# A change to a kernel

A Trainium2 kernel in raw Bass. Each change is traced through the code before it is run; then its result is given, and at the end why.

## The inputs

From the reference program:

~~~python
D_MODEL = 1024
BATCH = 1
SEQ = 256
DEPTH = 2
CHUNK = 64
N_MEM = 256
D_MIX = D_MODEL
D_GLA = D_MIX // 2
D_SGU = D_MIX - D_GLA
GLA_HEADS = 4
D_QK = D_GLA // 2
GLA_DK = D_QK // GLA_HEADS
GLA_DV = D_GLA // GLA_HEADS
GATE_RANK = 16
GATE_TEMP = 16.0
SGU_GROUPS = 4
SGU_BLOCK = 128
SGU_CH = D_SGU // SGU_GROUPS
XATTN_HEADS = 4
XATTN_DH = D_MODEL // XATTN_HEADS
N_EXPERTS = 16
N_EXPERT_GROUPS = 4
EXPERTS_PER_GROUP = N_EXPERTS // N_EXPERT_GROUPS
TOP_K = 2
D_EXPERT = D_MODEL // 2
DN_ALPHA = (2.0 * DEPTH) ** 0.25
DN_BETA = (8.0 * DEPTH) ** -0.25
LN_EPS = 1e-5
RMS_EPS = 1e-6
D_IN = 2 * D_QK + 2 * D_GLA + GATE_RANK + 2 * D_SGU
DEPTH_2 = 1
F32 = jnp.float32
EPS = 1e-6
PLE_DIM = 256
A_HEADS = 8
A_HEAD_DIM = 64
A_WIDTH = A_HEADS * A_HEAD_DIM
MOBA_BLOCK = 256
MOBA_TOPK = 3
MOBA_QCHUNK = 16
SSD_D_INNER = D_MODEL
SSD_HEAD_DIM = 64
SSD_HEADS = SSD_D_INNER // SSD_HEAD_DIM
SSD_GROUPS = 2
SSD_D_STATE = 128
SSD_CONV = 4
SSD_CHUNK = 256
MOE_GROUPS = 4
OFF_Q = 0
def setup_inputs(seed=0):
    out = dict(first_inputs(seed))
    for name, value in second_inputs(seed + 1).items():
        if name != "x":
            out[name + "_2"] = value
    return out
def setup_inputs(seed=0):
    import zlib
    import numpy as np
    out = dict(_drawn_inputs(seed))
    spreads = {}
    factors = {'d_skip_2': 5.133,
     'ssd_norm_g_2': 3.056,
     'ffn_norm_g_2': 2.682,
     'b_rg_2': 4.382,
     'b_re_2': 8.0,
     'final_norm_g_2': 2.857}
    for name, (base, spread) in spreads.items():
        noise = np.random.default_rng([zlib.crc32(name.encode()), seed]).standard_normal(out[name].shape)
        drawn = base * np.exp(spread * noise) if base else spread * noise
        out[name] = jnp.asarray(drawn.astype(out[name].dtype))
    for name, factor in factors.items():
        out[name] = (out[name] * factor).astype(out[name].dtype)
    return out
~~~

## The kernel

This version passes the check below. Parts that the changes do not touch are left out, as marked.

~~~python
from contextlib import ExitStack
import concourse.bass as bass
from concourse import mybir
F32 = mybir.dt.float32
F32R = mybir.dt.float32r
ACT = mybir.ActivationFunctionType
ALU = mybir.AluOpType
AX = mybir.AxisListType.X
P = 128
CHUNK_COLS = 2048
RAW = 4
UNIT = 1024
SPLIT = 6
HEAD = 3
TAIL = 3
SLOTS = 4
# ... lines 17 to 20 left out
    def link(self, ins):
        self.n += 1
        ins.then_inc(self.sem, 1)
        self.eng.wait_ge(self.sem, self.n)
def build(nc, a, out):
    DEPTH, D = a["w_in"].shape[0], a["w_in"].shape[1]
    T = a["x"].shape[1]
    TT = T // P
    KC = D // P
    NE, FF = a["w_gate"].shape[1], a["w_gate"].shape[3]
# ... lines 31 to 36 left out
    DK, DV = DQK // GH, DGLA // GH
    LCH = 64
    SG = a["w_s"].shape[1]
    XH = 4
    XD = D // XH
    ALPHA = (2.0 * DEPTH) ** 0.25
    LN_EPS, RMS_EPS = 1e-5, 1e-6
    GATE_TEMP = 16.0
    AH, AD = 8, 64
    SH = a["a_log_2"].shape[1]
# ... lines 47 to 52 left out
    PLE = a["p_2"].shape[3]
# ... lines 54 to 62 left out
    def cols(w, c0, j):
        return w.rearrange("(c p) n -> p c n", p=P)[:, 4 * j:4 * j + 4, c0:c0 + 512]
    def rows(w, j):
        return w.rearrange("(c p) n -> p c n", p=P)[:, 2 * j:2 * j + 2, :]
# ... lines 67 to 71 left out
    job = {}
    turns = [0] * SLOTS
    next_slot = 0
    moe_at = []
    def plan_job(*names):
        nonlocal next_slot
        for name in names:
# ... lines 79 to 87 stand in the diff
            if k == 2 * len(sources) - 1:
                last_of_job[n_units] = names[-1]
            else:
                plain += 1
            n_units += 1
    T_SLOT, G_SLOT, U_SLOT, Y0_SLOT = 0, 1, 2, 3
    H_SLOT, Y_SLOT, SUM_SLOTS = 0, 1, (2, 3)
    OWN = P // 2
# ... lines 96 to 110 stand in the diff
        return UNITS * e + 16 if e < NE - 1 else UNITS * e + 8
    def plan_moe(gate, up, down):
# ... lines 113 to 126 left out
        next_slot = 0
    for l in range(DEPTH):
        L = f"{l}."
        plan_job(L + "xT0", L + "xT1")
        w = a["w_in"][l]
        for name, c0, small in (("qk", O_Q, ("aT", "z")), ("v", O_V, ("memT0", "memT1", "wsT", "decay", "qT")),
                                ("vs", O_VS, ("kv0", "kv1")), ("u", O_U, ("mix_sgu", "o0", "o1")), ("r", O_R, ())):
            plan_dense([cols(w, c0, j) for j in range(2)], L + name)
# ... lines 135 to 152 stand in the diff
    HB = 4
    columns = {"q": O_Q2, "k": O_K2, "v": O_V2} | {f"xb{b}": O_XB2 + 512 * b for b in range(XB_BLOCKS)}
    columns |= {f"{g}{b}": c0 + 512 * b for g, c0 in (("z", O_Z2), ("ga", O_GA2), ("gb", O_GB2)) for b in range(2)}
    between = {"q": ("dtT", "dt"), "v": ("s0",), "xb0": ("pT0", "s1"), "xb1": ("oT0", "pT1", "s2"), "xb2": ("oT1", "pT2", "s3"),
               "z0": ("oT2", "pT3", "cs"), "z1": ("oT3", "csT", "cb", "xs0", "xs1"), "ga0": ("csb0",), "ga1": ("y0", "csb1"),
               "gb0": ("y1", "csb2"), "gb1": ("y2", "csb3")}
# ... lines 159 to 176 stand in the diff
    plan_dense([rows(a["w_ple_gate_2"][0], j) for j in range(4)], "2.pg0", "2.pg1")
# ... lines 178 to 185 left out
    for n in range(N_UNITS // 2):
        since = n - moe_at[expert_loads[n]][0] // 2 if n in expert_loads else 0
        slot = min(range(RAW + (since >= 4) + (since >= 8)), key=lambda k: newest[k])
# ... lines 189 to 194 left out
    with ExitStack() as ctx:
        def sb(name, shape, dt=F32):
            return ctx.enter_context(nc.sbuf_tensor(name, shape, dt))
        def sem(name):
            return ctx.enter_context(nc.semaphore(name))
# ... lines 200 to 207 left out
        W1, W2, W3 = (sb(f"work{i}", [P, 2048]) for i in range(1, 4))
        with ExitStack() as dense_only:
            GA, GB = (dense_only.enter_context(nc.sbuf_tensor(f"gate_{k}", [P, 2048], F32)) for k in "ab")
            XB = dense_only.enter_context(nc.sbuf_tensor("xbc", [P, CB * T], F32))
            W0 = dense_only.enter_context(nc.sbuf_tensor("work0", [P, 2048], F32))
# ... lines 213 to 217 left out
        norm_p = sb("norm_params", [P, 2, D])
# ... lines 219 to 227 left out
        bias = sb("bias", [P, 16 + 20 + 3 * SH])
# ... lines 229 to 236 left out
        ps = ctx.enter_context(nc.psum_tensor("ps", [P, 2 * SLOTS, 512], F32))
# ... lines 238 to 242 left out
        names = """ident_ready small_loaded narrow_loaded norm_loaded rank_loaded mixp_loaded mem_loaded rows_loaded p_loaded
            consts_ready narrow_high narrow_ready act_chain dve_chain pool_chain turned_high normed
# ... lines 245 to 251 stand in the diff
         gate_silu, hid_ready, hid_turned, hid_high, hid_low, y_added) = (
# ... lines 253 to 256 left out
        def slot_ps(name):
            s = job[name][0]
            return ps[:, 2 * s:2 * s + 2, :].rearrange("p b n -> p (b n)")
# ... lines 260 to 262 left out
        def wait_full(eng, name):
            slot, turn = job[name]
            eng.wait_ge(filled[slot], turn + 1)
        def wait_released(eng, name):
            slot, turn = job[name]
            eng.wait_ge(free[slot], turn + 1)
        def frees(ins, name):
            ins.then_inc(free[job[name][0]], 1)
        def wait_unit_used(eng, n):
            if n in last_of_job:
                wait_full(eng, last_of_job[n])
            else:
                eng.wait_ge(unit_used, plain_before[n] + 1)
        def gate_used(m, e):
            return moe_at[m][0] + gate_at(e) + 3
        def up_used(m, e):
            return moe_at[m][0] + gate_at(e) + 7
# ... lines 280 to 331 left out
        summed = GA[:].rearrange("p (t n) -> p t n", t=TT)
# ... lines 333 to 338 left out
        pT = GA[:].rearrange("p (h b t) -> p h b t", h=XH, b=TT)
        silu_g = W0[:, 0:1024].rearrange("p (t n) -> p t n", t=TT)
        hid = W0[:, 1024:2048].rearrange("p (t n) -> p t n", t=TT)
        y_acc = W1[:].rearrange("p (t n) -> p t n", t=TT)
# ... lines 343 to 358 left out
        def stat(at, *shape):
            n = 1
            for k in shape:
                n *= k
            flat = st[:, at:at + n]
            if len(shape) == 1:
                return flat
            dims = " ".join("abcd"[:len(shape)])
            return flat.rearrange(f"p ({dims}) -> p {dims}", **dict(zip("abcd", shape)))
        def minus_half(*shape):
# ... lines 369 to 371 left out
            if len(shape) == 1:
# ... lines 373 to 378 stand in the diff
        v_bn, v_mv, v_rstd = stat(64, TT, SG, 6), stat(112, TT, SG, 2), stat(128, TT, SG, 1)
# ... lines 380 to 394 left out
        h_tok = W0[:].rearrange("p (t n) -> p t n", t=TT)
# ... lines 396 to 411 left out
        p_tok = norm_p[:, 1, 0:TT * PLE].rearrange("p (t n) -> p t n", t=TT)
# ... lines 413 to 417 left out
        def bcast(vec, n):
            return vec.rearrange("(a n) -> a n", a=1).to_broadcast([P, n])
        norms = [(a["ln_g"][l, k], a["ln_b"][l, k]) for l in range(DEPTH) for k in range(3)]
        norms += [(a[k][0] if k != "final_norm_g_2" else a[k], None)
# ... lines 422 to 428 stand in the diff
            for t in range(TT):
# ... lines 430 to 442 left out
        def _(pool):
            chain = Counter(pool, S["pool_chain"])
# ... lines 445 to 488 left out
            def root(v):
                nonlocal roots
                roots += 1
                pool.wait_ge(S["var_ready"], roots)
                nc.gpsimd.tensor_tensor(v, v, minus_half(*v.shape[1:]), ALU.pow).then_inc(S["rstd_ready"], 1)
            def load_norm(k):
                if k:
                    pool.wait_ge(S["normed"], TT * k)
                g, b = norms[k]
                pool.dma_start(norm_p[:, 0, :], bcast(g, D)).then_inc(S["norm_loaded"], 16)
                if b is not None:
                    pool.dma_start(norm_p[:, 1, :], bcast(b, D)).then_inc(S["norm_loaded"], 16)
# ... lines 501 to 508 left out
            for l in range(DEPTH):
                if l:
                    pool.wait_ge(S["normed"], TT * 3 * l)
                    load_layer(l)
# ... lines 513 to 523 stand in the diff
            load_norm(3 * DEPTH + 2)
# ... lines 525 to 530 left out
        def _(pe):
            n = 0
            def begin(name):
                slot, turn = job[name]
                if turn:
                    pe.wait_ge(free[slot], turn)
# ... lines 537 to 549 left out
            MAIN, AUX = (act_high, act_low), (aux_high, aux_low)
# ... lines 551 to 553 left out
            def dense_cols(name, src=MAIN, after_two=None, head=None):
# ... lines 555 to 582 left out
                for j in range(HEAD if head is not None else 0, 4):
# ... lines 584 to 591 left out
                    if j == 1 and after_two is not None:
                        after_two()
# ... lines 594 to 601 stand in the diff
                        wh, wl = weights(n, 512 * b, 512 * b + 512)
# ... lines 603 to 610 left out
                begun = 0
                if head is not None or halves is not None:
# ... lines 613 to 618 stand in the diff
                    for t in range(TT):
                        wait_released(pe, halves[0] if halves is not None else head[t])
# ... lines 621 to 625 left out
                ended = 2 * chunks - TAIL if tail else 2 * chunks
# ... lines 627 to 696 left out
            def turn_tiles(src, names, ready=None, before=0, idle=(0, 0)):
                for t, name in enumerate(names):
                    begin(name)
                    for _ in range(idle[t]):
                        pe.matmul(slot_banks(name)[:, 0, 0:T], ident[:], tri[:, 0, :], start=True, stop=True)
                    if ready is not None:
                        pe.wait_ge(ready, before + t + 1)
                    dst = slot_ps(name).rearrange("p (c s) -> p c s", s=P)
                    for c in range(KC):
                        i = pe.transpose(dst[:, c, :], src[:, t, c * P:c * P + P], ident[:])
                    full(i, name)
            def turn(src, name, width):
                C = width // P
                begin(name)
                dst = slot_ps(name).rearrange("p (c t) -> p c t", t=T)
                for c in range(C):
                    for t in range(TT):
                        i = pe.transpose(dst[:, c, t * P:t * P + P], src[:, t, c * P:c * P + P], ident[:])
                full(i, name)
# ... lines 716 to 895 left out
            def operand_ready(*names):
                for name in names:
                    wait_released(pe, name)
            pe.wait_ge(S["ident_ready"], 1)
            for l in range(DEPTH):
# ... lines 901 to 906 left out
                    turn_tiles(x, (L + "xT0", L + "xT1"), S["normed"], TT * (3 * l - 1), idle=(8, 0))
# ... lines 908 to 981 left out
                dense_cols(L + "xva", AUX, lambda: turn_tiles(x, (L + "x1T0", L + "x1T1"), S["normed"], TT * 3 * l))
# ... lines 983 to 1013 left out
                narrow(L + "router", N_R, NE, (L + "x2T0", L + "x2T1"))
# ... lines 1015 to 1021 stand in the diff
                    for par in range(2):
                        rows = slice(AD * par, AD * par + AD)
# ... lines 1024 to 1026 left out
            def weights_turned(k):
# ... lines 1028 to 1035 left out
                full(i, f"2.pT{k}")
# ... lines 1037 to 1042 stand in the diff
                    pe.matmul(dst[:, 0:T], v2[:, 0, cols_h], p2T[:, par, 0:T], start=True, stop=False)
# ... lines 1044 to 1052 left out
            def sources():
# ... lines 1054 to 1071 left out
            def decays(k):
                wait_released(pe, "2.csT")
                begin(f"2.csb{k}")
                for h in range(HB):
                    sel = ident[0:SH, HB * k + h:HB * k + h + 1].to_broadcast([SH, P])
                    i = pe.matmul(slot_ps(f"2.csb{k}")[:, h * T:h * T + T], sel, csT, start=True, stop=True)
                full(i, f"2.csb{k}")
# ... lines 1079 to 1092 left out
            dense_turned("2.q", head=("2.xT0", "2.xT1"))
# ... lines 1094 to 1100 stand in the diff
            scores(1)
# ... lines 1102 to 1109 left out
            cumulative()
# ... lines 1111 to 1119 stand in the diff
                decays(k + 1)
            operand_ready(*[f"2.oT{k}" for k in range(AH // 2)])
            dense_rows(("2.ya0", "2.ya1"), 2, AUX, after_two=lambda: scanned(3))
            turn_tiles(zs, ("2.uT0", "2.uT1"), S["normed"], TT * (3 * DEPTH + 1))
# ... lines 1124 to 1126 left out
            turn_tiles(h_tok, ("2.x1T0", "2.x1T1"), S["normed"], TT * (3 * DEPTH + 2), idle=(2, 4))
# ... lines 1128 to 1138 left out
        def _(act):
# ... lines 1140 to 1142 left out
            def split(count):
                nonlocal n
                for _ in range(count):
                    if n < N_UNITS:
                        c = n // 2
                        act.wait_ge(loaded[raw_slot[c]], 16 * raw_turn[c])
                        if n >= SPLIT:
                            wait_unit_used(act, n - SPLIT)
                        A(split_unit(n)[0], raw_unit(n), ACT.Copy).then_inc(high_ready, 1)
                    n += 1
            def turned_high(dst, names, width=4):
                for k, name in enumerate(names):
                    wait_full(act, name)
                    src = slot_ps(name)[:, 0:width * T].rearrange("p (c t) -> p c t", t=T)
                    A(dst[:, width * k:width * k + width, :], src, ACT.Copy).then_inc(S["turned_high"], 1)
            def tiles_high(dst, names, first=0):
                for t, name in enumerate(names, first):
                    wait_full(act, name)
                    A(dst[:, :, t * P:t * P + P], slot_ps(name).rearrange("p (c s) -> p c s", s=P), ACT.Copy).then_inc(S["turned_high"], 1)
            def narrow_copied(name, width):
                wait_full(act, name + "T")
                frees(A(narT[0:width], slot_ps(name + "T")[0:width, 0:T], ACT.Copy), name + "T")
# ... lines 1165 to 1170 stand in the diff
                    at_k = (P + 2 * NE) * k
                    A(turner[:, at_k:at_k + P], ident[:], ACT.Copy, scale=scale)
                act.wait_ge(S["gates_ready"], m + 1)
# ... lines 1174 to 1177 left out
                for g in range(GROUPS):
# ... lines 1179 to 1189 stand in the diff
            def packed(m, q, g, src):
                act.wait_ge(x_filled[m], GROUPS * q + g + 1)
                for_slots = own_group(q, g).rearrange("p c e h s -> p h (c e) s")
                A(for_slots, src.rearrange("p h (k s) -> p h k s", s=OWN), ACT.Copy).then_inc(x_packed[m], 1)
            def experts_all(m):
                G, TS = ps[:, 2 * G_SLOT:2 * G_SLOT + 2, :], ps[:, 2 * T_SLOT:2 * T_SLOT + 2, :]
                split(2)
                for e in range(NE):
# ... lines 1198 to 1200 left out
                    A(silu_g, G, ACT.Silu).then_inc(gate_silu[m], 1)
# ... lines 1202 to 1207 stand in the diff
                def silu(e):
                    act.wait_ge(hidden_filled[m], e + 1)
                    A(siluT, HS[:, 1, 0:FC * OWN], ACT.Silu).then_inc(silu_done[m], 1)
                def hidden(e):
# ... lines 1212 to 1214 left out
                    A(hT[:, :, 0:OWN], hidT.rearrange("p (c s) -> p c s", c=FC), ACT.Copy).then_inc(hidden_high[m], 1)
# ... lines 1216 to 1245 left out
                if m == DEPTH:
                    act.wait_ge(low_ready, last_lent_unit + 1)
                    for t, s in enumerate(SUM_SLOTS):
# ... lines 1249 to 1254 stand in the diff
                    A(x_tok[0][:, t, :], src[:, t, :], ACT.Copy).then_inc(S["tok_high"], 1)
                    A(y_acc[:, t, :], x[:, t, :], ACT.Copy, scale=scale).then_inc(S["residual_ready"], 1)
            for l in range(DEPTH):
                L = f"{l}."
                tiles_high(act_high, (L + "xT0", L + "xT1"))
# ... lines 1260 to 1293 left out
                tiles_high(act_high, (L + "yT0", L + "yT1"))
# ... lines 1295 to 1303 left out
                tiles_high(act_high, (L + "x1T0", L + "x1T1"))
# ... lines 1305 to 1312 left out
                for t in range(TT):
                    act.wait_ge(S["smax_ready"], TT * l + t + 1)
                    for h in range(XH):
                        i = A(prob[:, t, h, :], slot_ps(L + f"s{t}")[:, h * T:h * T + T], ACT.Exp, bias=neg_max[:, t, h:h + 1],
                              scale=float(XD) ** -0.5, accum_out=p_sum[:, t, h:h + 1])
# ... lines 1318 to 1320 left out
                for t in range(TT):
                    wait_full(act, L + f"pT{t}")
# ... lines 1323 to 1334 stand in the diff
                for f in range(4):
# ... lines 1336 to 1349 left out
            def decay_factors(k):
                wait_released(act, f"2.csb{k}")
                A(decay2, decay2, ACT.Exp).then_inc(S["e_ready"], 1)
# ... lines 1353 to 1386 left out
            read_out("2.z1", zs[:, :, 512:1024], ACT.Silu)
# ... lines 1388 to 1406 stand in the diff
            narrow_copied("2.router", NE + 4)
            act.wait_ge(S["router_max"], DEPTH + 1)
            A(g_prob, g_prob, ACT.Exp).then_inc(S["router_exp"], 1)
            act.wait_ge(S["arg_ready"], 1)
            A(probs, probs, ACT.Exp).then_inc(S["arg_exp"], 1)
# ... lines 1412 to 1420 left out
                A(sig[:, t, lo:hi], slot_ps(f"2.pg{t}")[:, lo:hi], ACT.Sigmoid).then_inc(S["gate_made"], 1)
            def squared(k):
                t, lo, hi = pieces[k]
                act.wait_ge(S["mixed"], k + 1)
                A(squares[:, t, lo:hi], x[:, t, lo:hi], ACT.Square, scale=float(D) ** -0.5, accum_out=final_ms[:, k:k + 1]).then_inc(S["squared"], 1)
# ... lines 1426 to 1432 left out
        def _(dve):
            V = nc.vector
            chain = Counter(dve, S["dve_chain"])
# ... lines 1436 to 1442 stand in the diff
                    if n < N_UNITS:
                        dve.wait_ge(high_ready, n + 1)
                        V.tensor_tensor(split_unit(n)[1], raw_unit(n), split_unit(n)[0].bitcast(F32), ALU.subtract).then_inc(low_ready, 1)
                    n += 1
            def turned_low(low, high, names, width=4):
                nonlocal turned
                for k, name in enumerate(names):
                    turned += 1
                    dve.wait_ge(S["turned_high"], turned)
# ... lines 1452 to 1454 left out
            def tiles_low(low, high, names, first=0):
                nonlocal turned
                for t, name in enumerate(names, first):
                    turned += 1
                    dve.wait_ge(S["turned_high"], turned)
# ... lines 1460 to 1462 left out
            def root_inverted(ins):
                nonlocal roots
                roots += 1
# ... lines 1466 to 1475 stand in the diff
                    link(V.bn_aggr(mean_var[:, t, :], bn[:, t, :, :]))
                    root_inverted(V.tensor_scalar(rstd[:, t, :], mean_var[:, t, 1:2], LN_EPS, None, ALU.add))
                split(splits)
                dve.wait_ge(S["norm_loaded"], norm_need[k])
                for t in range(TT):
# ... lines 1481 to 1519 stand in the diff
                rivals, own = (v.unsqueeze(k).to_broadcast([P, TT * 4, 4, 4]) for k in (2, 3))
# ... lines 1521 to 1550 left out
                V.scalar_tensor_tensor(groups(pick), rank, 2.0, over_e(g_first), ALU.is_lt, ALU.mult).then_inc(S["picks_ready"], 1)
                link(V.tensor_tensor(top, top, over_e(g_first), ALU.mult))
                normalised(flat(top))
                V.tensor_tensor(gates, flat(top), r_inv.to_broadcast([P, TT, NE]), ALU.mult).then_inc(S["gates_ready"], 1)
# ... lines 1555 to 1567 left out
                V.scalar_tensor_tensor(groups(pick), rank, 2.0, over_e(g_first), ALU.is_lt, ALU.mult).then_inc(S["picks_ready"], 1)
# ... lines 1569 to 1574 left out
                V.tensor_tensor(probs, probs, pick, ALU.mult).then_inc(S["arg_ready"], 1)
# ... lines 1576 to 1580 left out
                V.tensor_tensor(gates, probs, r_inv.to_broadcast([P, TT, NE]), ALU.mult).then_inc(S["gates_ready"], 1)
# ... lines 1582 to 1590 left out
                V.tensor_copy(most, most).then_inc(S["routed"], 1)
# ... lines 1592 to 1596 left out
            def routing_input_low(names, src, m):
                for t in range(TT):
                    tiles_low(act_low, act_high, names[t:t + 1], t)
# ... lines 1600 to 1616 stand in the diff
                        finished(m, [y_acc[:, t, :] for t in range(TT)], None)
# ... lines 1618 to 1632 stand in the diff
                split(TAIL)
                dve.wait_ge(S["residual_ready"], TT * (m + 1))
                flat2 = lambda b: b.rearrange("p b n -> p (b n)")
                split(2)
                for e in range(NE):
                    wait_unit_used(dve, up_used(m, e))
# ... lines 1639 to 1706 left out
                    tiles_low(act_low, act_high, (L + "xT0", L + "xT1"))
# ... lines 1708 to 1775 left out
                        i = V.scalar_tensor_tensor(ymix[:, t, DGLA + g * P:DGLA + g * P + P], slot_banks(L + "mix_sgu")[:, t, at],
                                                   b_s[l][:, g:g + 1], gelu_u[:, t, at], ALU.add, ALU.mult)
# ... lines 1778 to 1796 left out
                tiles_low(act_low, act_high, (L + "yT0", L + "yT1"))
# ... lines 1798 to 1801 left out
                tiles_low(act_low, act_high, (L + "x1T0", L + "x1T1"))
# ... lines 1803 to 1860 left out
            def decay_logs(k):
                wait_full(dve, f"2.csb{k}")
                for h in range(HB):
                    hh = HB * k + h
                    src = slot_ps(f"2.csb{k}")[:, h * T:h * T + T]
                    V.tensor_scalar(decay2[:, h, 0:T], src, cs[:, 0, hh:hh + 1], 0.0, ALU.subtract, ALU.min)
                    i = V.tensor_scalar(decay2[:, h, T:T + P], src[:, P:T], cs[:, 1, hh:hh + 1], 0.0, ALU.subtract, ALU.min)
                frees(i, f"2.csb{k}")
# ... lines 1869 to 1914 left out
                i = V.tensor_tensor(cbT[:, g, T:T + P], slot_banks("2.cb")[:, g, T:T + P], tri[:, 1, P:T], ALU.mult)
# ... lines 1916 to 1923 stand in the diff
                split(2)
# ... lines 1925 to 1930 left out
# ... lines 1931 to 1937 stand in the diff
# ... lines 1938 to 1942 left out
                i.then_inc(S["normed"], 1)
            for t in range(TT):
                wait_full(dve, f"2.ya{t}")
                if t == 0:
# ... lines 1947 to 1953 stand in the diff
# ... lines 1954 to 1956 left out
                V.tensor_tensor(ga[:, t, :], ga[:, t, :], gb[:, t, :], ALU.add).then_inc(S["m2_ready"], 1)
# ... lines 1958 to 1977 left out
                V.tensor_tensor(x[:, t, lo:hi], x[:, t, lo:hi], sig[:, t, lo:hi], ALU.add).then_inc(S["mixed"], 1)
            def scaled(k):
                t, lo, hi = pieces[k]
                V.scalar_tensor_tensor(sig[:, t, lo:hi], x[:, t, lo:hi], rstd[:, t, :], norm_p[:, 0, lo:hi], ALU.mult, ALU.mult).then_inc(S["out_ready"], 1)
# ... lines 1982 to 2007 left out
~~~

## The check

Each version is built for the chip and then run in the instruction-level simulator with its race detector on. The run must end, and the outputs must be finite and agree with the reference within bounds. A version can fail by a data race, a semaphore race, a deadlock, NaN or inf, wrong values, a read of memory that it has not written, or a refusal by the build. The simulator fills memory that was never written with NaN and refuses most reads of bytes that still belong to an earlier tile.

## Change 1, to the kernel above

~~~diff
--- before.py
+++ after.py
@@ -79,9 +79,19 @@
             job[name] = (next_slot, turns[next_slot])
             turns[next_slot] += 1
             next_slot = (next_slot + 1) % SLOTS
-    def plan_dense(sources, *names):
+    def plan_in(slots, *names):
+        nonlocal next_slot
+        for name, slot in zip(names, slots):
+            next_slot = slot
+            plan_job(name)
+    def slots_of(*names):
+        return [job[name][0] for name in names]
+    def plan_dense(sources, *names, slots=None):
         nonlocal n_units, plain
-        plan_job(*names)
+        if slots is None:
+            plan_job(*names)
+        else:
+            plan_in(slots, *names)
         stream.extend(sources)
         for k in range(2 * len(sources)):
             plain_before[n_units] = plain
@@ -96,15 +106,8 @@
     QUAD = 4
     GROUPS = KC // 2
     UNITS = 12
-    def plan_routing(L, turned_input):
-        nonlocal next_slot
-        for t in range(TT):
-            next_slot = SUM_SLOTS[TT - 1 - t]
-            plan_job(L + turned_input + str(t))
-        next_slot = H_SLOT
-        plan_job(L + "routerT", L + "router")
-        next_slot = H_SLOT
-        plan_job(L + "pos")
+    def plan_routing(L, turned_input, slots):
+        plan_in(slots, L + turned_input + "0", L + turned_input + "1", L + "routerT", L + "router", L + "pos")
     def gate_at(e):
         return UNITS * e - 4 if e else 0
     def down_at(e):
@@ -135,18 +138,21 @@
             if l == 0 and name == "vs":
                 plan_job("colc")
             plan_job(*[L + s for s in small])
-        plan_job(L + "yT0", L + "yT1")
-        plan_dense([cols(a["wk_x"][l], 0, j) for j in range(2)], L + "k0a", L + "k0b")
-        plan_dense([rows(a["w_out"][l], j) for j in range(4)], L + "h0", L + "h1")
-        plan_dense([cols(a["wk_x"][l], 512, j) for j in range(2)], L + "k1a", L + "k1b")
-        plan_job(L + "x1T0", L + "x1T1")
-        plan_dense([cols(a["wv_x"][l], 0, j) for j in range(2)], L + "xva")
-        for b in range(2):
-            plan_dense([cols(a["wq_x"][l], 512 * b, j) for j in range(2)], L + f"q{b}a", L + f"q{b}b")
-        plan_dense([cols(a["wv_x"][l], 512, j) for j in range(2)], L + "xvb")
-        plan_job(L + "s0", L + "s1", L + "pT0", L + "pT1", L + "oT0", L + "oT1")
-        plan_dense([rows(a["wo_x"][l], j) for j in range(4)], L + "xh0", L + "xh1")
-        plan_routing(L, "x2T")
+        s0, s1, s2, s3 = slots_of(L + "mix_sgu", L + "o0", L + "o1", L + "r")
+        plan_dense([cols(a["wk_x"][l], 0, j) for j in range(2)], L + "k0a", L + "k0b", slots=(s0, s1))
+        plan_in((s2, s3), L + "yT0", L + "yT1")
+        plan_dense([rows(a["w_out"][l], j) for j in range(4)], L + "h0", L + "h1", slots=(s2, s3))
+        plan_dense([cols(a["wk_x"][l], 512, j) for j in range(2)], L + "k1a", L + "k1b", slots=(s0, s1))
+        plan_dense([cols(a["wv_x"][l], 0, j) for j in range(2)], L + "xva", slots=(s2,))
+        plan_in((s3, s0), L + "x1T0", L + "x1T1")
+        for b, q_slots in enumerate(((s1, s3), (s0, s2))):
+            plan_dense([cols(a["wq_x"][l], 512 * b, j) for j in range(2)], L + f"q{b}a", L + f"q{b}b", slots=q_slots)
+        plan_dense([cols(a["wv_x"][l], 512, j) for j in range(2)], L + "xvb", slots=(s3,))
+        s_late = SUM_SLOTS[1 - SUM_SLOTS.index(s3)]
+        p_early = s0 + s2 - s_late
+        plan_in((s1, s_late, p_early, s1, s3, s_late), L + "s0", L + "s1", L + "pT0", L + "pT1", L + "oT0", L + "oT1")
+        plan_dense([rows(a["wo_x"][l], j) for j in range(4)], L + "xh0", L + "xh1", slots=(p_early, s1))
+        plan_routing(L, "x2T", (3, 2, 0, 1, 0))
         plan_moe(a["w_gate"][l], a["w_up"][l], a["w_down"][l])
     w = a["w_in_2"][0]
     plan_job("2.xT0", "2.xT1")
@@ -159,18 +165,20 @@
     for name, c0 in columns.items():
         jobs = ("a", "b") if name[0] in "qkx" else ("",)
         plan_dense([cols(w, c0, j) for j in range(2)], *[f"2.{name}{ab}" for ab in jobs])
-        if name == "ga0":
-            first_decay = next_slot
+        if name == "ga1":
+            first_scan = next_slot
             plan_job("2.pT")
-            next_slot = first_decay
+            next_slot = first_scan
         plan_job(*[f"2.{small}" for small in between.get(name, ())])
     plan_dense([rows(a["w_out_a_2"][0], j) for j in range(2)], "2.ya0", "2.ya1")
     plan_job("2.y3")
-    plan_job("2.uT0", "2.uT1")
-    plan_dense([rows(a["w_out_b_2"][0], j) for j in range(4)], "2.yb0", "2.yb1")
-    plan_job("2.mT0", "2.mT1")
-    plan_dense([rows(a["w_out_2"][0], j) for j in range(4)], "2.h0", "2.h1")
-    plan_routing("2.", "x1T")
+    products, turns_in = slots_of("2.ya0", "2.ya1"), slots_of("2.csb3", "2.y3")
+    plan_in(turns_in, "2.uT0", "2.uT1")
+    plan_dense([rows(a["w_out_b_2"][0], j) for j in range(4)], "2.yb0", "2.yb1", slots=products)
+    plan_in(turns_in, "2.mT0", "2.mT1")
+    plan_dense([rows(a["w_out_2"][0], j) for j in range(4)], "2.h0", "2.h1", slots=products)
+    plan_routing("2.", "x1T", (3, 0, 1, 0, 1))
+    assert set(turns_in) == {0, 3}
     plan_moe(a["w_gate_2"][0], a["w_up_2"][0], a["w_down_2"][0])
     plan_job("2.x2T0", "2.x2T1")
     plan_dense([a["w_ple_proj_2"][0].rearrange("(c p) n -> p c n", p=P)], "2.pp0", "2.pp1")
@@ -245,7 +253,7 @@
             soft_ready kdec_ready osq_ready vnorm_ready ymix_ready
             smax_ready exp_ready p_ready router_max router_exp moe_added
             conv_done xbc_ready dt_soft dt_ready e_ready m_ready u_ready usq_ready m2_ready
-            arg_ready arg_exp half_filled gate_made mixed squared out_ready var_ready rstd_ready stored picks_ready gates_ready routed tok_high tok_low residual_ready""".split()
+            arg_ready arg_exp mean_ready mix_loaded centre_ready ssq_ready half_filled gate_made mixed squared out_ready var_ready rstd_ready stored picks_ready gates_ready routed tok_high tok_low residual_ready""".split()
         S = {n: sem(n) for n in names}
         (picks_made, gates_high, turner_ready, x_filled, x_packed, gu_copied, hidden_filled, silu_done, hidden_done,
          hidden_high, hidden_low, slots_filled, spread_copied, gates_copied, y_high_done, y_low_done, sums_done,
@@ -373,6 +381,9 @@
                 return exponent[:, 0:n]
             dims = " ".join("abc"[:len(shape)])
             return exponent[:, 0:n].rearrange(f"p ({dims}) -> p {dims}", **dict(zip("abc", shape)))
+        neg_mean, ssq = stat(632, TT, 1), stat(634, TT, 1)
+        mix_g = GA[:, 0:D]
+        junk = GB[:].rearrange("p (t n) -> p t n", t=TT)
         bn, mean_var, rstd = stat(0, TT, 2, 6), stat(24, TT, 2), stat(28, TT, 1)
         chunk_decay = stat(32, PAIRS, NCH)
         o_ms, o_rs = stat(40, TT, GH), stat(48, TT, GH)
@@ -422,7 +433,8 @@
                   for k in ("mix_norm_g_2", "ssd_norm_g_2", "ffn_norm_g_2", "final_norm_g_2")]
         norm_need = []
         for g, b in norms:
-            norm_need.append((norm_need[-1] if norm_need else 0) + (16 if b is None else 32))
+            apart = len(norm_need) == 3 * DEPTH
+            norm_need.append((norm_need[-1] if norm_need else 0) + (0 if apart else 16 if b is None else 32))
         block = ctx.enter_context(nc.Block())
         @block.sync
         def _(sp):
@@ -513,11 +525,17 @@
                 root(v_rstd)
                 root(o_rs)
                 for k in range(3):
+                    if 3 * l + k + 1 == 3 * DEPTH:
+                        wait_unit_used(pool, up_used(l, NE - QUAD - 1))
+                        pool.dma_start(mix_g, bcast(norms[3 * DEPTH][0], D)).then_inc(S["mix_loaded"], 16)
                     for t in range(TT):
                         root(rstd[:, t, :])
-                    load_norm(3 * l + k + 1)
+                    if 3 * l + k + 1 < 3 * DEPTH:
+                        load_norm(3 * l + k + 1)
+            pool.wait_ge(S["normed"], TT * 3 * DEPTH)
             pool.dma_start(p_tok, a["p_2"][0, 0].rearrange("(t p) n -> p t n", p=P)).then_inc(S["p_loaded"], 16)
-            root(rstd)
+            for t in range(TT):
+                root(rstd[:, t, :])
             load_norm(3 * DEPTH + 1)
             for t in range(TT):
                 root(u_rs[:, t, :])
@@ -594,8 +612,9 @@
                 full(i, name)
             def dense_rows(names, chunks, src=MAIN, head=None, halves=None, tail=False, after_two=None, half_made=None):
                 nonlocal n
-                for t in range(TT):
-                    begin(names[t])
+                if head is None:
+                    for t in range(TT):
+                        begin(names[t])
                 last = 2 * chunks - 1
                 def with_high(n, k, t, banks=(0, 1)):
                     for b in banks:
@@ -613,6 +632,8 @@
                     begun = HEAD
                     for t in range(TT):
                         high_made(halves[0] if halves is not None else head[t])
+                        if head is not None:
+                            begin(names[t])
                         for k in range(HEAD):
                             unit_ready(n + k)
                             with_high(n + k, k, t)
@@ -1015,7 +1036,7 @@
                 sums_started(l)
                 places(L + "pos", l)
                 experts(l)
-            turn_tiles(h_tok, ("2.xT0", "2.xT1"), S["normed"], TT * 3 * DEPTH, idle=(26, 0))
+            turn_tiles(h_tok, ("2.xT0", "2.xT1"), S["normed"], TT * 3 * DEPTH, idle=(14, 0))
             def scores(k):
                 begin(f"2.s{k}")
                 for t in range(TT):
@@ -1037,6 +1058,7 @@
             def values_mixed(k):
                 begin(f"2.oT{k}")
                 wait_released(pe, f"2.pT{k}")
+                wait_released(pe, "2.v")
                 for par in range(2):
                     cols_h = slice((2 * k + par) * AD, (2 * k + par + 1) * AD)
                     dst = slot_banks(f"2.oT{k}")[AD * par:AD * par + AD, 0, :]
@@ -1094,7 +1116,7 @@
             narrow("2.dt", N_DT, SH)
             dense_turned("2.k")
             dense_cols("2.v")
-            operand_ready("2.qa", "2.qb", "2.ka", "2.kb", "2.v")
+            operand_ready("2.qa", "2.qb", "2.ka", "2.kb")
             scores(0)
             dense_turned("2.xb0")
             weights_turned(0)
@@ -1111,9 +1133,10 @@
             dense_cols("2.z1")
             values_mixed(3)
             sources()
+            dense_cols("2.ga0")
+            decays(0)
             pe.wait_ge(S["p_loaded"], 16)
-            dense_cols("2.ga0", after_two=lambda: turn(p_tok, "2.pT", PLE))
-            decays(0)
+            turn(p_tok, "2.pT", PLE)
             for k, name in enumerate(("2.ga1", "2.gb0", "2.gb1")):
                 dense_cols(name)
                 scanned(k)
@@ -1165,6 +1188,17 @@
             def read_out(name, dst, func=ACT.Copy, scale=1.0, width=512):
                 wait_full(act, name)
                 frees(A(dst, slot_banks(name)[:, :, 0:width], func, scale=scale), name)
+            def squared(src, t, **centre):
+                A(junk[:, t, :], src, ACT.Square, accum_out=ssq[:, t, :], **centre).then_inc(S["ssq_ready"], 1)
+            def second_of_sums(m, src, arrived):
+                if arrived is not None:
+                    act.wait_ge(arrived, 2)
+                else:
+                    act.wait_ge(y_added[m], TT * NE)
+                chain.link(A(y_acc[:, 1, :], src, ACT.Copy, accum_out=neg_mean[:, 1, :]))
+                A(neg_mean[:, 1, :], neg_mean[:, 1, :], ACT.Copy, scale=-1.0 / D).then_inc(S["mean_ready"], 1)
+                act.wait_ge(S["mean_ready"], m + 1)
+                squared(y_acc[:, 1, :], 1, bias=neg_mean[:, 1, :])
             def experts(m):
                 nonlocal n
                 for k, scale in enumerate((1.0, 0.0, 1.0)):
@@ -1179,11 +1213,11 @@
                     s = (H_SLOT, Y_SLOT)[g % 2]
                     packed(m, 0, g, ps[:, 2 * s:2 * s + 2, :])
                 act.wait_ge(S["routed"], m + 1)
-                first = n
+                first = n, chain.n
                 with act.If(act.value_load(crowded[0:1, 0:1], min_val=0, max_val=1) == 1):
                     experts_own(m)
                 assert n == moe_at[m][0] + UNITS * NE + SPLIT
-                n = first
+                n, chain.n = first
                 with act.Else():
                     experts_all(m)
                 assert n == moe_at[m][0] + UNITS * NE + SPLIT
@@ -1202,6 +1236,8 @@
                     act.wait_ge(hid_turned[m], e + 1)
                     A(aux_high[:, 0:FC, :], TS.rearrange("p b n -> p (b n)").rearrange("p (c t) -> p c t", t=T), ACT.Copy).then_inc(hid_high[m], 1)
                     split(UNITS if e < NE - 1 else 4 + SPLIT)
+                if m < DEPTH:
+                    second_of_sums(m, y_acc[:, 1, :], None)
             def experts_own(m):
                 HS, YS = (ps[:, 2 * s:2 * s + 2, :] for s in (H_SLOT, Y_SLOT))
                 flat = lambda b: b.rearrange("p b n -> p (b n)")
@@ -1249,6 +1285,8 @@
                         act.wait_ge(sums_done[m], t + 1)
                         A(x[:, t, :], flat(ps[:, 2 * s:2 * s + 2, :]), ACT.Copy).then_inc(S["moe_added"], 1)
                 split(1)
+                if m < DEPTH:
+                    second_of_sums(m, flat(ps[:, 2 * SUM_SLOTS[1]:2 * SUM_SLOTS[1] + 2, :]), sums_done[m])
             def routing_input(names, src, scale):
                 for t in range(TT):
                     tiles_high(act_high, names[t:t + 1], t)
@@ -1323,12 +1361,18 @@
                     frees(A(pT[:, :, :, t * P:t * P + P], slot_ps(L + f"pT{t}").rearrange("p (h b t) -> p h b t", h=XH, b=TT),
                             ACT.Copy), L + f"pT{t}")
                 turned_high(act_high, (L + "oT0", L + "oT1"))
-                split(8)
+                for t, units in enumerate((8 - TAIL, TAIL)):
+                    split(units)
+                    act.wait_ge(S["centre_ready"], TT * l + t + 1)
+                    squared(summed[:, t, :], t, bias=neg_mean[:, t, :])
                 routing_input((L + "x2T0", L + "x2T1"), x, ALPHA)
                 narrow_copied(L + "router", NE)
                 act.wait_ge(S["router_max"], l + 1)
                 A(probs, probs, ACT.Exp).then_inc(S["router_exp"], 1)
                 experts(l)
+            for t in range(TT):
+                act.wait_ge(S["normed"], TT * (3 * DEPTH - 1) + t + 1)
+                squared(x[:, t, :], t)
             tiles_high(act_high, ("2.xT0", "2.xT1"))
             def conv_silu(b):
                 act.wait_ge(S["conv_done"], b + 1)
@@ -1388,19 +1432,18 @@
             mixed_high(3)
             for k, (name, dst, b) in enumerate((("ga0", ga, 0), ("ga1", ga, 1), ("gb0", gb, 0), ("gb1", gb, 1))):
                 split(4)
+                read_out(f"2.{name}", dst[:, :, 512 * b:512 * b + 512], ACT.Sigmoid)
+                decay_factors(k)
                 if k == 0:
                     turned_high(p_high, ("2.pT",), PLE // P)
-                read_out(f"2.{name}", dst[:, :, 512 * b:512 * b + 512], ACT.Sigmoid)
-                decay_factors(k)
             split(2)
             for t in range(TT):
                 act.wait_ge(S["u_ready"], t + 1)
                 for g in range(SGR):
                     i = A(usq[:, t, g * 512:g * 512 + 512], zs[:, t, g * 512:g * 512 + 512], ACT.Square, accum_out=u_ms[:, t, g:g + 1])
                 i.then_inc(S["usq_ready"], 1)
-            split(2)
             tiles_high(aux_high, ("2.uT0", "2.uT1"))
-            split(8)
+            split(10)
             tiles_high(act_high, ("2.mT0", "2.mT1"))
             split(8)
             routing_input(("2.x1T0", "2.x1T1"), h_tok, 1.0)
@@ -1436,7 +1479,7 @@
             link = chain.link
             n = 0
             turned = 0
-            roots = 0
+            roots = sums_of_squares = means = centres = 0
             def split(count):
                 nonlocal n
                 for _ in range(count):
@@ -1466,10 +1509,8 @@
                 ins.then_inc(S["var_ready"], 1)
             def root_ready():
                 dve.wait_ge(S["rstd_ready"], roots)
-            def layer_norm(k, src, centred, splits=0, arrived=None):
-                for t in range(TT):
-                    if arrived is not None:
-                        dve.wait_ge(arrived, t + 1)
+            def layer_norm(k, src, centred, splits=0):
+                for t in range(TT):
                     for b in range(2):
                         i = V.bn_stats(bn[:, t, b, :], src[t][:, 512 * b:512 * b + 512])
                     link(i)
@@ -1481,39 +1522,63 @@
                     link(V.scalar_tensor_tensor(centred[:, t, :], src[t], mean_var[:, t, 0:1], norm_p[:, 0, :], ALU.subtract, ALU.mult))
                     dve.wait_ge(S["rstd_ready"], roots - TT + t + 1)
                     V.scalar_tensor_tensor(x[:, t, :], centred[:, t, :], rstd[:, t, :], norm_p[:, 1, :], ALU.mult, ALU.add).then_inc(S["normed"], 1)
+            def squares_summed(t):
+                nonlocal sums_of_squares
+                sums_of_squares += 1
+                dve.wait_ge(S["ssq_ready"], sums_of_squares)
+                root_inverted(V.tensor_scalar(rstd[:, t, :], ssq[:, t, :], 1.0 / D, LN_EPS, ALU.mult, ALU.add))
+            def scaled(t):
+                root_ready()
+                V.scalar_tensor_tensor(x[:, t, :], x[:, t, :], rstd[:, t, :], norm_p[:, 1, :], ALU.mult, ALU.add).then_inc(S["normed"], 1)
+            def norm_of_sums(k, src, arrived):
+                dve.wait_ge(S["norm_loaded"], norm_need[k])
+                if arrived is not None:
+                    dve.wait_ge(arrived, 1)
+                for b in range(2):
+                    i = V.bn_stats(bn[:, 0, b, :], src[0][:, 512 * b:512 * b + 512])
+                link(i)
+                link(V.bn_aggr(mean_var[:, 0, :], bn[:, 0, :, :]))
+                root_inverted(V.tensor_scalar(rstd[:, 0, :], mean_var[:, 0, 1:2], LN_EPS, None, ALU.add))
+                link(V.scalar_tensor_tensor(x[:, 0, :], src[0], mean_var[:, 0, 0:1], norm_p[:, 0, :], ALU.subtract, ALU.mult))
+                scaled(0)
+                nonlocal means
+                means += 1
+                dve.wait_ge(S["mean_ready"], means)
+                link(V.scalar_tensor_tensor(x[:, 1, :], y_acc[:, 1, :], neg_mean[:, 1, :], norm_p[:, 0, :], ALU.add, ALU.mult))
+                squares_summed(1)
+                scaled(1)
             def branch_normed(k, names, scale):
+                nonlocal centres
                 dve.wait_ge(S["norm_loaded"], norm_need[k])
                 for t in range(TT):
-                    add_branch_tile(names[t], t, summed, scale)
-                    for b in range(2):
-                        i = V.bn_stats(bn[:, t, b, :], summed[:, t, 512 * b:512 * b + 512])
-                    link(i)
-                    link(V.bn_aggr(mean_var[:, t, :], bn[:, t, :, :]))
-                    root_inverted(V.tensor_scalar(rstd[:, t, :], mean_var[:, t, 1:2], LN_EPS, None, ALU.add))
-                    link(V.scalar_tensor_tensor(summed[:, t, :], summed[:, t, :], mean_var[:, t, 0:1], norm_p[:, 0, :], ALU.subtract, ALU.mult))
-                    root_ready()
-                    V.scalar_tensor_tensor(x[:, t, :], summed[:, t, :], rstd[:, t, :], norm_p[:, 1, :], ALU.mult, ALU.add).then_inc(S["normed"], 1)
+                    add_branch_tile(names[t], t, summed, scale, neg_mean[:, t, :])
+                    V.tensor_scalar(neg_mean[:, t, :], neg_mean[:, t, :], -1.0 / D, None, ALU.mult).then_inc(S["centre_ready"], 1)
+                    centres += 1
+                    dve.wait_ge(S["centre_ready"], centres)
+                    link(V.scalar_tensor_tensor(x[:, t, :], summed[:, t, :], neg_mean[:, t, :], norm_p[:, 0, :], ALU.add, ALU.mult))
+                    squares_summed(t)
+                    scaled(t)
             def rms_tile(k, t, src, dst, scratch):
                 link(V.scalar_tensor_tensor(scratch[:, t, :], src[:, t, :], 1.0 / D, src[:, t, :], ALU.mult, ALU.mult, accum_out=rstd[:, t, :]))
                 root_inverted(V.tensor_scalar(rstd[:, t, :], rstd[:, t, :], RMS_EPS, None, ALU.add))
                 root_ready()
                 dve.wait_ge(S["norm_loaded"], norm_need[k])
                 V.scalar_tensor_tensor(dst[:, t, :], src[:, t, :], rstd[:, t, :], norm_p[:, 0, :], ALU.mult, ALU.mult).then_inc(S["normed"], 1)
-            def rms_norm(k, src, dst, scratch):
-                for t in range(TT):
-                    i = V.scalar_tensor_tensor(scratch[:, t, :], src[:, t, :], 1.0 / D, src[:, t, :], ALU.mult, ALU.mult, accum_out=rstd[:, t, :])
-                link(i)
-                root_inverted(V.tensor_scalar(rstd, rstd, RMS_EPS, None, ALU.add))
-                root_ready()
-                dve.wait_ge(S["norm_loaded"], norm_need[k])
-                for t in range(TT):
-                    V.scalar_tensor_tensor(dst[:, t, :], src[:, t, :], rstd[:, t, :], norm_p[:, 0, :], ALU.mult, ALU.mult).then_inc(S["normed"], 1)
+            def rms_norm(src, dst):
+                nonlocal sums_of_squares
+                dve.wait_ge(S["mix_loaded"], 16)
+                for t in range(TT):
+                    sums_of_squares += 1
+                    dve.wait_ge(S["ssq_ready"], sums_of_squares)
+                    root_inverted(V.tensor_scalar(rstd[:, t, :], ssq[:, t, :], 1.0 / D, RMS_EPS, ALU.mult, ALU.add))
+                    root_ready()
+                    V.scalar_tensor_tensor(dst[:, t, :], src[:, t, :], rstd[:, t, :], mix_g, ALU.mult, ALU.mult).then_inc(S["normed"], 1)
             def add_branch(names, dst, scale):
                 for t, name in enumerate(names):
                     add_branch_tile(name, t, dst, scale)
-            def add_branch_tile(name, t, dst, scale):
+            def add_branch_tile(name, t, dst, scale, total=None):
                 wait_full(dve, name)
-                frees(V.scalar_tensor_tensor(dst[:, t, :], x[:, t, :], scale, slot_ps(name), ALU.mult, ALU.add), name)
+                frees(V.scalar_tensor_tensor(dst[:, t, :], x[:, t, :], scale, slot_ps(name), ALU.mult, ALU.add, accum_out=total), name)
                 wait_released(dve, name)
             def ranks(v):
                 v = v.rearrange("p t g e -> p (t g) e")
@@ -1600,17 +1665,17 @@
                     dve.wait_ge(S["tok_high"], TT * m + t + 1)
                     V.tensor_tensor(x_tok[1][:, t, :], src[:, t, :], x_tok[0][:, t, :].bitcast(F32), ALU.subtract).then_inc(S["tok_low"], 1)
             def experts(m):
-                nonlocal n, turned, roots
+                nonlocal n, turned, roots, sums_of_squares, means
                 dve.wait_ge(S["routed"], m + 1)
-                begun = n, turned, roots, chain.n
+                begun = n, turned, roots, sums_of_squares, means, chain.n
                 with dve.If(dve.value_load(crowded[0:1, 0:1], min_val=0, max_val=1) == 1):
                     experts_own(m)
                     if m < DEPTH:
                         finished(m, [ps[:, 2 * s:2 * s + 2, :].rearrange("p b n -> p (b n)") for s in SUM_SLOTS], sums_done[m])
                         split(1)
-                ended = n, turned, roots, chain.n
+                ended = n, turned, roots, sums_of_squares, means, chain.n
                 assert n == moe_at[m][0] + UNITS * NE + SPLIT
-                n, turned, roots, chain.n = begun
+                n, turned, roots, sums_of_squares, means, chain.n = begun
                 with dve.Else():
                     experts_all(m)
                     if m < DEPTH:
@@ -1618,15 +1683,15 @@
                     else:
                         for t in range(TT):
                             V.tensor_copy(x[:, t, :], y_acc[:, t, :]).then_inc(S["moe_added"], 1)
-                assert ended == (n, turned, roots, chain.n)
+                assert ended == (n, turned, roots, sums_of_squares, means, chain.n)
             def finished(m, sums, arrived):
-                layer_norm(3 * m + 2, sums, y_acc, arrived=arrived)
+                norm_of_sums(3 * m + 2, sums, arrived)
                 if m < DEPTH - 1:
                     V.memset(aT, 1.0)
                     tiles_low(act_low, act_high, (f"{m + 1}.xT0", f"{m + 1}.xT1"))
                 else:
                     dve.wait_ge(S["normed"], TT * 3 * DEPTH)
-                    rms_norm(3 * DEPTH, x, h_tok, W3[:].rearrange("p (t n) -> p t n", t=TT))
+                    rms_norm(x, h_tok)
                     tiles_low(act_low, act_high, ("2.xT0", "2.xT1"))
             def experts_all(m):
                 U, TS, Y0 = (ps[:, 2 * s:2 * s + 2, :] for s in (U_SLOT, T_SLOT, Y0_SLOT))
@@ -1916,8 +1981,8 @@
             frees(i, "2.cb")
             wait_released(dve, "2.cb")
             split(4)
+            decay_logs(0)
             turned_low(p_low, p_high, ("2.pT",), PLE // P)
-            decay_logs(0)
             for k in range(3):
                 split(2)
                 decay_weights(k)
@@ -1931,7 +1996,6 @@
             wait_released(dve, "2.z1")
             for t in range(TT):
                 V.tensor_tensor(zs[:, t, :], zs[:, t, :], xs[:, t, :], ALU.mult).then_inc(S["u_ready"], 1)
-            split(2)
             dve.wait_ge(S["norm_loaded"], norm_need[3 * DEPTH + 1])
             for t in range(TT):
                 dve.wait_ge(S["usq_ready"], t + 1)
@@ -1947,7 +2011,7 @@
                     wait_released(dve, "2.ga1")
                 frees(V.tensor_tensor(ga[:, t, :], ga[:, t, :], slot_ps(f"2.ya{t}"), ALU.mult), f"2.ya{t}")
             tiles_low(aux_low, aux_high, ("2.uT0", "2.uT1"))
-            split(8 - TAIL)
+            split(10 - TAIL)
             for t in range(TT):
                 wait_full(dve, f"2.yb{t}")
                 if t == 0:
~~~

### Trace

1. Hunks in order.
- `plan_in`, `slots_of`, `plan_dense(slots=)`: explicit PSUM slots, which set `job` turns.
- `plan_routing`: slots passed in.
- Layer plan: yT, k0, h, k1, xva, x1T, q, xvb, s, pT, oT, xh get slots s0..s3.
- Second part: `2.pT` moves from ga0 to ga1; uT, yb, mT, h and routing get slots.
- Semaphores `mean_ready`, `mix_loaded`, `centre_ready`, `ssq_ready`.
- `neg_mean`, `ssq` in `st` 632..635; `mix_g` in GA; `junk` in GB; `norm_need` skips one entry.
- Pool: early DMA of `mix_g`, per-tile roots.
- PE: `begin` placed later under `head`; idle 14; `2.v` wait moved; pT after `decays(0)`.
- ACT: `squared`, `second_of_sums`, splits regrouped.
- DVE: `norm_of_sums`, `branch_normed`, `rms_norm`, counters, split regrouping.

2. Slots at l=0: xT 0,1; qk 2; aT 3; z 0; v 1; memT 2,3; wsT 0; decay 1; qT 2; vs 3; colc 0; kv 1,2; u 3; mix_sgu 0; o0 1; o1 2; r 3. So (s0..s3) = (0,1,2,3), `s_late` = 2, `p_early` = 0. At l=1 there is no colc: (3,0,1,2), `s_late` = 3, `p_early` = 3+1-3 = 1. All indices are legal; `SUM_SLOTS.index(s3)` finds 3, then 2.

3. Does the turn order on a slot match the PE order? At l=0, slot 0 holds mix_sgu, k0a, k1a, x1T1, q1a, pT0, xh0, routerT, pos. Slot 1 holds o0, k0b, k1b, q0a, s0, pT1, xh1, router. Slot 2 holds o1, yT0, h0, xva, q1b, s1, oT1, x2T1. Slot 3 holds r, yT1, h1, x1T0, q0b, xvb, oT0, x2T0. The stream order k0, h, k1, xva, q0, q1, xvb, xh is unaltered. k0 and yT share no slot, so their relative order is free. The printed call begins xva before x1T, and these differ too. x1T1 needs k1a released; under the earlier plan xva, begun sooner, already needed that. No cycle appears; the calls in the left-out part of PE are not visible.

4. h0 now takes yT0's slot. Does `begin` stall against its own operand? The new lines put `begin(names[t])` after `high_made(...head[t])`. The slot is released by `tiles_low` on yT, which needs no h unit. In a call with `head`, the later loop's `wait_released(pe, ... head[t])` already required its operand's release before any unit could finish. The moved begin adds no cycle.

5. Second part: q 2,3; dtT 0; dt 1; k 2,3; v 0; s0 1; xb0 2,3; pT0 0; s1 1; xb1 2,3; oT0, pT1, s2 = 0,1,2. Taking `XB_BLOCKS` as 3 (width 1024 + 2*2*128), xb2 3,0; oT1, pT2, s3 = 1,2,3; z0 0; oT2, pT3, cs = 1,2,3; z1 0; oT3, csT, cb, xs0, xs1 = 1,2,3,0,1; ga0 2; csb0 3; ga1 0; pT 1, y0 1, csb1 2; gb0 3; y1 0, csb2 1; gb1 2; y2 3, csb3 0; ya 1,2; y3 3. `assert set(turns_in) == {0, 3}` holds. On slot 1 the PE order is xs1, pT, y0, as planned. The release of `2.v` is demanded in `values_mixed`; `scores` does not read v2, and pT0's begin on slot 0 waits for v anyway.

6. Do ACT and DVE agree around pT? ACT does read_out, `decay_factors(0)`, then `turned_high`; DVE does `decay_logs(0)`, then `turned_low`; PE does `decays(0)`, then `turn`. All three orders match.

7. Routing for "2.": x1T 3,0; routerT 1; router 0; pos 1. Slot 2, used by the sums, last held h1, which DVE consumes before x1 exists. Slot 3 held x1T0, read before the router. The waits in `sums_started` and `places` are left out, but the data flow orders these accesses.

8. Split counts. `experts_all` on ACT does 2 + 15*12 + 10 = 192 = `UNITS`*`NE`, so it enters at moe_at+6. Backward: split(8) puts mT at yb_end+6; split(10) puts uT at ya_end+4. All ya units are split by then, and yb's head needs 3 units of the 4 available. The DVE change is also -2, +2.

In cross attention, ACT is at xh_end-2 before its splits. split(5) ends at index xh_end+2, waiting for unit xh_end-4, which precedes a tail of 3; so `centre_ready` for tile 0 is not blocked if xh uses the tail form. Split(3) then needs the last xh units, which PE finishes without ACT. That closes the deadlock question as far as the call is printed.

9. Sum and square counters. ACT raises `ssq_ready` at xattn t0, t1 and at MoE tile 1: 3 per layer, 6, then 2 for the rms, 8. DVE takes 2 in `branch_normed`, 1 in `norm_of_sums`, 2 in `rms_norm`: 8, in the same order. `mean_ready` is 1 then 2, and ACT waits m+1. `centre_ready` is 2 per layer provided `branch_normed` serves only xh; `layer_norm` keeps its `splits` argument, which fits a separate caller for h. Both If arms restore `chain.n` and the counters.

10. Roots: Pool runs two per norm, tile by tile; `norm_of_sums` raises tile 0 then tile 1, and `rms_norm` two. `norm_need` gives index 3*DEPTH a zero step, and `load_norm(3 * DEPTH + 1)` waits for `normed` = TT*7 = 14, after the rms norm. The p_tok DMA into `norm_p[:, 1]` waits for 12, after the last `scaled(1)` read.

11. Same-engine reads. The Trainium skill's VectorE page warns that DRAIN does not protect a statistic read by the next instruction. `neg_mean` from `accum_out` is waited through `wait_released`, then through `centre_ready`; `x[:, 1, :]` is linked before `scaled`. On ACT, `chain.link` separates the accumulator from the scaling, and `mean_ready` separates that from `bias=`.

12. PSUM: DVE reads slot 2 for tile 0 and ACT reads slot 3 for tile 1 after `act.wait_ge(arrived, 2)`. The PSUM page makes only the same bank and quadrant collide; these are banks 4,5 against 6,7. DVE reads tile 1 from `y_acc` after `mean_ready`. The overwritten residual was PE's input to the sums, finished by `sums_done`. In the other arm `y_added` reaching TT*NE orders the in-place copy.

13. Names: `scaled` and `squared` are defined again later in the same functions. Every call of the new ones runs while tracing the layers, before the rebinding, so the right function is found.

14. GA and GB. `mix_g` lands in GA after `up_used(l, 11)`. ACT's reads of `summed` precede the splits PE consumed; DVE's reads precede `normed`. Whether another MoE tensor lies there at that moment is left out, as is the width of `st`. `junk` is written after xh or after the sums; its last other readers are not printed. `ga` is refilled only after h_tok, made from `mix_g`, has been turned.

15. No printed line breaks. Two additions carry the most risk. The early DMA into GA is guarded by `wait_unit_used(pool, up_used(l, NE - QUAD - 1))`, with its reader guarded by `dve.wait_ge(S["mix_loaded"], 16)`. The two-engine MoE norm is closed by `mean_ready` and `ssq_ready`. The forecast is a pass, with a race on GA or GB as the residual risk.

Verdict before the run: it passes the check (chance of passing: 77 in 100).

### Result

The version passed the check.

## Why change 1 passed

A near version failed with a data race:

~~~text
RaceCondition: Single-core race (core 0)
READ(norm_params) without proper synchronization with prior op WRITE(norm_params) that updates p_loaded to 16, but this READ only waited on p_loaded >= 0. The prior op is SDMA packets on SWDGE queue 0 (qPoolDynamic) engines 0,1,2,3,4,5,6,7,8,9,10,11,12,13,14,15 (#42 on engine 0).
Prior Instruction I-969 :  PL DMACopy out=[dt.float32@norm_params_set+1024:[[2048, 128], [256, 2], [1, 256]]] in=[dt.float32@in_p_2_set:[[256, 128], [32768, 2], [1, 256]]] queue=qPoolDynamic mode=Copy oob_is_err=True cce_op=AluOpType.bypass single_packet=False ant_dge_precooked=False  update:S[p_loaded]+=16
[cut]
~~~

From that version to this one:

~~~diff
--- before.py
+++ after.py
@@ -533,4 +533,5 @@
                     if 3 * l + k + 1 < 3 * DEPTH:
                         load_norm(3 * l + k + 1)
+            pool.wait_ge(S["normed"], TT * 3 * DEPTH)
             pool.dma_start(p_tok, a["p_2"][0, 0].rearrange("(t p) n -> p t n", p=P)).then_inc(S["p_loaded"], 16)
             for t in range(TT):
~~~

The change stops calling `load_norm` at index `3 * DEPTH`, because `mix_g` now goes to GA. That call also held `pool.wait_ge(S["normed"], TT * k)`, with k = 6 a wait for 12. In the passing kernel before the change, it ran just before the `p_tok` DMA and protected the shared bytes: `p_tok` is `norm_p[:, 1, 0:TT * PLE]`, the row that holds the layer norm's bias.

The last layer's `scaled(1)` still reads `norm_p[:, 1, :]` after Pool has run that tile's `root`, so Pool can reach the DMA while the read is pending. The added `pool.wait_ge(S["normed"], TT * 3 * DEPTH)` restores the wait. `normed` rises by 2 per norm, three norms per layer, two layers: 12, and the twelfth increment hangs on that very read.

The near version differs only by this line. Its message names the DMA I-969 writing `norm_params` from offset 1024 and a READ that waited on `p_loaded` >= 0. The reader is cut off; likely it is DVE's `scaled(1)`. It is not the PE transpose of `p_tok`, which waits for 16.

The deciding rule comes from the code and the message: overwriting a row must wait until its last reader is known to have finished, here by that reader's increment of `normed`. Timing on a chip is not run.

The trace in hindsight. The forecast was right. Step 10 decided it: the `p_tok` DMA "waits for 12, after the last `scaled(1)` read". The near run confirms that this wait carries the order. Step 15 ranked the GA load and the two-engine norm as riskier and did not name this wait, though step 10 had closed it.

No step that carries the verdict is proved false, but two contain slips. Step 4 says that h0 "now" takes yT0's slot; the earlier plan gave both the same slot too. Step 13 says that every call runs while tracing the layers; ACT's `squared(x[:, t, :], t)` calls stand after that loop, though still before the rebinding. The slot lists, 192 units, 8 squares and 12 and 14 for `normed` recount correctly.

Steps 3, 7, 8, 9, 12 and 14 rest partly on left-out lines, as does step 5 for `scores`; step 5 also takes `XB_BLOCKS` as 3. The pass settles the doubts on GA and GB for the simulator only, and only for the `If` arms that this run took.

To carry over. When a change removes or skips a load helper, list the waits inside it and check whether a later DMA into the same buffer relied on one of them; here the row's last reader had to be waited for again.
